# Hybrid decoder: gated linear attention layer, then stick-breaking attention with paged cache

A Trainium2 kernel in Tile, and a series of changes to it. Each change is traced through the code, then its result is given.

The kernel runs two decoder layers over 1024 prompt rows and 64 sample rows: gated linear attention with carried states, then stick-breaking attention, where the sample rows also read paged keys and values. A `Timeline` heap holds callbacks with times, and `line.run()` pops them in time order, which is the written order of the instructions. Projections on PE use activations and weights split into high and low parts (`H`, `HS`, `whi`, `wlo`), and the 64 sample rows carry both parts in one 128-row matmul that `whole_rows` adds up. PSUM holds four tags, `acc`, `z`, `o` and `tr`, with two banks each, while SBUF pools such as `at1` and `at2` are opened and closed along the timeline. `manual_schedule(engines=ENGINES)` fixes the order of PE only; Tile orders the other engines and adds all waits.

## The inputs

The reference program's inputs, by name, type and shape:

~~~text
x_prompt: float32 [1, 1024, 1024]
x_sample: float32 [8, 8, 1024]
state_gla: float32 [1, 8, 4, 128, 256]
cache_k: float32 [1, 20, 128, 16, 64]
cache_v: float32 [1, 20, 128, 16, 64]
page_table: int32 [8, 2]
norm_gain: float32 [2, 1024]
w_in_a: float32 [1, 1024, 3088]
w_alpha_up: float32 [1, 16, 512]
b_alpha: float32 [1, 512]
onorm_a: float32 [1, 256]
w_out_a: float32 [1, 1024, 1024]
w_in_b: float32 [1, 1024, 4096]
qnorm_b: float32 [1, 64]
knorm_b: float32 [1, 64]
sb_bias: float32 [1, 16]
w_out_b: float32 [1, 1024, 1024]
~~~

## The kernel

This version passes the check below.

~~~python
import heapq
from contextlib import ExitStack
import concourse.bass as bass
import concourse.tile as tile
from concourse import mybir
from concourse._compat import with_exitstack
from concourse.masks import make_identity
F32 = mybir.dt.float32
F32R = mybir.dt.float32r
BF = mybir.dt.bfloat16
I32 = mybir.dt.int32
AF = mybir.ActivationFunctionType
OP = mybir.AluOpType
AX = mybir.AxisListType
D = 1024
NK = D // 128
SEQ = 1024
NP = SEQ // 128
NS = 64
NB = 8
TS = 8
GH, DK, DV = 4, 128, 256
RANK = 16
TAU = 16.0
SH, DH = 16, 64
PAIRS = SH // 2
WA = 2 * GH * DK + 2 * GH * DV + RANK
WB = 4 * D
EPS = 1e-6
NEG = -1e30
CH = [(0, 384), (384, 384), (768, 320)]
def cut(base, offset, ap):
    return bass.AP(tensor=base.tensor, offset=base.offset + offset, ap=ap)
ENGINES = {mybir.EngineType.PE}
class Timeline:
    def __init__(self):
        self.heap, self.n, self.now = [], 0, -1e9
    def at(self, time, fn, *args):
        assert time >= self.now, (time, self.now)
        heapq.heappush(self.heap, (time, self.n, fn, args))
        self.n += 1
    def run(self):
        while self.heap:
            self.now, _, fn, args = heapq.heappop(self.heap)
            fn(*args)
class Weight:
    def __init__(self, load):
        self.load, self.first, self.last = load, 1e9, -1e9
        self.hi = self.lo = None
    def use(self, time):
        self.first, self.last = min(self.first, time), max(self.last, time)
@with_exitstack
def tile_hybrid_decoder(ctx, tc, x_prompt, x_sample, state_gla, cache_k, cache_v, page_table,
                        norm_gain, w_in_a, w_alpha_up, b_alpha, onorm_a, w_out_a,
                        w_in_b, qnorm_b, knorm_b, sb_bias, w_out_b,
                        y_p, y_s, st_p, st_s, nk_p, nv_p, nk_s, nv_s):
    nc = tc.nc
    PSUM = bass.MemoryType.PSUM
    const = ctx.enter_context(tc.tile_pool(name="const", bufs=1))
    hpool = ctx.enter_context(tc.tile_pool(name="hpool", bufs=1))
    RING, RAW = 10, 3
    wring = ctx.enter_context(tc.tile_pool(name="wring", bufs=RING))
    wraw = ctx.enter_context(tc.tile_pool(name="wraw", bufs=RAW))
    small = ctx.enter_context(tc.tile_pool(name="small", bufs=4))
    psum = ctx.enter_context(tc.tile_pool(name="psum", bufs=2, space=PSUM))
    dram = ctx.enter_context(tc.tile_pool(name="dram", bufs=1, space=bass.MemoryType.DRAM))
    ctx.enter_context(tc.manual_schedule(engines=ENGINES))
    line = Timeline()
    at = line.at
    pools = {}
    def opened(name, side="left"):
        cm = tc.tile_pool(name=name, bufs=2, side=side, reuse_waits="tile")
        pools[name] = cm.__enter__()
        pools[name, "cm"] = cm
    def closed(name):
        pools.pop((name, "cm")).__exit__(None, None, None)
        del pools[name]
    def sb(pool, name, shape, dtype=F32, bufs=2, tag=None):
        return pools[pool].tile(shape, dtype, name=name, tag=tag or name, bufs=bufs)
    def bank(name):
        return psum.tile([128, 512], F32, name=name)
    def rows(t):
        return 128 if t < NP else NS
    def cols(t):
        return slice(t * 128, t * 128 + rows(t))
    xp = x_prompt.rearrange("b s d -> (b s) d")
    xs = x_sample.rearrange("b s d -> (b s) d")
    yp = y_p.rearrange("b s d -> (b s) d")
    ys = y_s.rearrange("b s d -> (b s) d")
    nkp = nk_p.rearrange("l b s h d -> (l b s) (h d)")
    nvp = nv_p.rearrange("l b s h d -> (l b s) (h d)")
    nks = nk_s.rearrange("l b s h d -> (l b s) (h d)")
    nvs = nv_s.rearrange("l b s h d -> (l b s) (h d)")
    def rowsof(prompt, sample, t):
        return prompt[t * 128:(t + 1) * 128] if t < NP else sample
    o_d = [dram.tile([SEQ + NS, D], F32, name=f"o_d{i}") for i in range(2)]
    x1_d = dram.tile([SEQ + NS, D], F32, name="x1_d")
    H = [hpool.tile([128, NK, SEQ + NS], F32R, name=f"h{i}") for i in range(2)]
    HS = hpool.tile([128, NK, 128], F32R, name="hs")
    def bcast(dst, src, off, n):
        nc.sync.dma_start(dst, cut(src, off, [[0, 128], [1, n]]))
    entries = []
    def load_cols(src, width, k, first, step, segs, n):
        def f(raw):
            nc.sync.dma_start(raw[:, :segs * n].rearrange("p (s n) -> p s n", n=n),
                              cut(src, k * 128 * width + first, [[width, 128], [step, segs], [1, n]]))
            return segs * n
        return f
    def load_qk(h, k):
        def f(raw):
            for i in range(2):
                nc.sync.dma_start(raw[:, i * 256:(i + 1) * 256].rearrange("p (s n) -> p s n", n=128),
                                  cut(w_in_a, (k + i) * 128 * WA + h * DK, [[WA, 128], [GH * DK, 2], [1, 128]]))
            return 512
        return f
    def load_code(raw):
        nc.sync.dma_start(raw[:, :NK * RANK].rearrange("p (k n) -> p k n", n=RANK),
                          cut(w_in_a, WA - RANK, [[WA, 128], [128 * WA, NK], [1, RANK]]))
        return NK * RANK
    def weights(loads):
        got = [Weight(f) for f in loads]
        entries.extend(got)
        return got
    raws = {}
    def fetch(n):
        raw = wraw.tile([128, 512], F32, name="wr")
        raws[n] = raw, entries[n].load(raw)
    def split(n, pool, engine):
        e = entries[n]
        raw, m = raws.pop(n)
        if pool is None:
            e.hi, e.lo = wring.tile([128, 512], F32R, name="whi"), wring.tile([128, 512], F32R, name="wlo")
        else:
            e.hi, e.lo = (sb(pool, f"w{i}{n}", [128, 512], F32R, 1) for i in range(2))
        nc.vector.tensor_copy(e.hi[:, :m], raw[:, :m])
        engine.tensor_sub(e.lo[:, :m], raw[:, :m], e.hi[:, :m])
    def place_weights(own):
        inring, times = [], []
        for n, e in enumerate(entries):
            if n in own:
                pool, s = own[n]
            else:
                pool = None
                s = entries[inring[-RING]].last + 0.01 if len(inring) >= RING else e.first - 2.5
                inring.append(n)
            s = max([s] + [x + 0.002 for x in times[-1:]])
            assert s < e.first - 0.05, (n, s, e.first)
            times.append(s)
            at(s, split, n, pool, nc.vector if n % 3 == 2 else nc.gpsimd)
            at(times[n - RAW] + 0.001 if n >= RAW else -62.5, fetch, n)
    def rsqrt(dst, mean):
        nc.gpsimd.tensor_scalar(mean, mean, EPS, None, op0=OP.add)
        nc.gpsimd.tensor_tensor(dst, mean, half_exp[:mean.shape[0], :mean.shape[1]], op=OP.pow)
    def norm_sum(st, t):
        n = rows(t)
        st["xn"] = sb("mid", "n4", [128, D])
        ms = small.tile([128, 1], F32, name="ms")
        nc.scalar.activation(st["xn"][:n], st["x"][:n], AF.Square, scale=1.0 / 32.0, accum_out=ms[:n])
        st["rs"] = small.tile([128, 1], F32, name="rs")
        rsqrt(st["rs"][:n], ms[:n])
    def norm_mul(st, t, layer):
        n = rows(t)
        nc.vector.scalar_tensor_tensor(st["xn"][:n], st["x"][:n], st["rs"][:n], gain[layer][:n],
                                       op0=OP.mult, op1=OP.mult)
    def to_h(x, t, g, whole=False):
        n = rows(t)
        ks = slice(4 * g, 4 * g + 4)
        tr = psum.tile([128, 4, 128], F32, name="tr")
        for j in range(4):
            nc.tensor.transpose(tr[:, j, :n], x[:n, j * 128:(j + 1) * 128], ident[:n, :n])
        if t < NP:
            hi, lo = H[0][:, ks, cols(t)], H[1][:, ks, cols(t)]
        else:
            hi, lo = HS[:, ks, :NS], HS[:, ks, NS:]
        nc.scalar.activation(hi, tr[:, :, :n], AF.Copy)
        nc.vector.tensor_sub(lo, tr[:, :, :n], hi)
        if whole:
            nc.scalar.activation(H[0][:, ks, cols(t)], hi, AF.Copy)
            nc.vector.tensor_copy(H[1][:, ks, cols(t)], lo)
    def dense(i, t, w, st):
        def mm(k, x, part, first, last):
            if first:
                st["ps"] = bank("acc")
            nc.tensor.matmul(st["ps"], x, w[k].hi if part == 0 else w[k].lo, start=first, stop=last)
        todo = []
        for k in range(NK):
            if t < NP:
                xh, xl = H[0][:, k, cols(t)], H[1][:, k, cols(t)]
                todo += [(k, xh, 0), (k, xh, 1), (k, xl, 0)]
            else:
                todo += [(k, HS[:, k, :], 0), (k, HS[:, k, :], 1)]
        for j, (k, x, part) in enumerate(todo):
            when = i + (j + 0.5) / len(todo)
            w[k].use(when)
            at(when, mm, k, x, part, j == 0, j == len(todo) - 1)
    def dense_t(i0, i1, c0, n, m, w, pick, st, key):
        def mm(e, s, y, part, first, last):
            if first:
                st[key] = bank("acc")
            nc.tensor.matmul(st[key][:m, :n], (e.hi if part == 0 else e.lo)[:, s], y, start=first, stop=last)
        todo = []
        for k in range(NK):
            e, s = pick(w, k)
            yh, yl = H[0][:, k, c0:c0 + n], H[1][:, k, c0:c0 + n]
            todo += [(e, s, yh, 0), (e, s, yl, 0), (e, s, yh, 1)]
        for j, (e, s, y, part) in enumerate(todo):
            when = i0 + (i1 - i0) * (j + 0.5) / len(todo)
            e.use(when)
            at(when, mm, e, s, y, part, j == 0, j == len(todo) - 1)
    def whole_rows(st, pool):
        up = sb(pool, "xr", [128, 512], F32, 3)
        nc.scalar.activation(up[:64], st["ps"][64:128], AF.Copy)
        nc.vector.tensor_add(up[:64], st["ps"][:64], up[:64])
        st["ps"] = up
    ident = const.tile([128, 128], F32, name="ident")
    identb = const.tile([128, 128], BF, name="identb")
    half_exp = const.tile([128, 4], F32, name="half_exp")
    gain = {}
    def load_gain(i):
        gain[i] = sb("mid", "gain", [128, D], F32, 1)
        bcast(gain[i], norm_gain, i * D, D)
    def first_consts():
        nc.scalar.preload_act_table_set("natural_log_exp_and_others")
        make_identity(nc, ident)
        nc.vector.tensor_copy(identb, ident)
        nc.gpsimd.memset(half_exp, -0.5)
    opened("mid", "right")
    opened("l0")
    C0 = {}
    def c0(name, shape, dtype=F32):
        C0[name] = pools["l0"].tile(shape, dtype, name=name, bufs=1)
        return C0[name]
    def l0_consts():
        wup = c0("wup", [RANK, GH * DK])
        nc.sync.dma_start(wup, w_alpha_up[0])
        ba = c0("ba", [128, GH])
        nc.sync.dma_start(ba, cut(b_alpha, 0, [[1, 128], [DK, GH]]))
        bcast(c0("on", [128, DV]), onorm_a, 0, DV)
        cmask = c0("cmask", [128, 128])
        nc.gpsimd.memset(cmask, 1.0)
        nc.gpsimd.affine_select(cmask, cmask, pattern=[[1, 128]], compare_op=OP.is_ge, fill=0.0,
                                base=0, channel_multiplier=-1)
        blk = c0("blk", [64, NB])
        nc.gpsimd.memset(blk, 1.0)
        nc.gpsimd.affine_select(blk, blk, pattern=[[-TS, NB]], compare_op=OP.is_ge, fill=0.0,
                                base=0, channel_multiplier=1)
        nc.gpsimd.affine_select(blk, blk, pattern=[[TS, NB]], compare_op=OP.is_ge, fill=0.0,
                                base=TS - 1, channel_multiplier=-1)
        smask = c0("smask", [64, NB, TS])
        nc.vector.tensor_mul(smask, cmask[:64, :64].rearrange("p (b t) -> p b t", t=TS),
                             blk[:, :, None].to_broadcast([64, NB, TS]))
        for a, step in enumerate((64, 128)):
            for b, (np_, n) in enumerate(((384, 384), (256, 320))):
                r = c0(f"rst{a}{b}", [128, n], BF)
                nc.gpsimd.memset(r, 1.0)
                nc.gpsimd.memset(r[:, :np_].rearrange("p (c s) -> p c s", s=step)[:, :, 0:1], 0.0)
                if b:
                    nc.gpsimd.memset(r[:, 256:].rearrange("p (c s) -> p c s", s=TS)[:, :, 0:1], 0.0)
        nc.gpsimd.memset(c0("qdm", [128, NB * 72]), 0.0)
        c0("aT", [RANK, SEQ + NS])
    at(-70, first_consts)
    at(-69, load_gain, 0)
    at(-40, l0_consts)
    for t in range(NP + 1):
        st = {}
        def load_x(st, t):
            st["x"] = sb("mid", "x4", [128, D], F32, 3)
            nc.sync.dma_start(st["x"][:rows(t)], rowsof(xp, xs, t))
        at(-65 + t if t < 3 else t - 1.9, load_x, st, t)
        at(t + 0.1, norm_sum, st, t)
        at(t + 0.6, norm_mul, st, t, 0)
        for g in range(2):
            at(t + 1.2 + 0.2 * g, lambda st, t, g: to_h(st["xn"][:, g * 512:(g + 1) * 512], t, g, True), st, t, g)
    wcode = weights([load_code])
    codes = [(3.6, 4.6), (7.2, 8.2), (10.2, 11.2)]
    for c, (c_0, n) in enumerate(CH):
        st = {}
        dense_t(*codes[c], c_0, n, RANK, wcode, lambda w, k: (w[0], slice(k * RANK, (k + 1) * RANK)), st, "a")
        def keep_code(st, c_0, n):
            nc.scalar.activation(C0["aT"][:, c_0:c_0 + n], st["a"][:RANK, :n], AF.Copy)
        at(codes[c][1] + 0.03, keep_code, st, c_0, n)
    def decay_logits(st, h, c):
        c_0, n = CH[c]
        pa = bank("z")
        nc.tensor.matmul(pa[:, :n], C0["wup"][:, h * DK:(h + 1) * DK], C0["aT"][:, c_0:c_0 + n],
                         start=True, stop=True)
        st["xb"], st["t1"] = sb("l0", "xb", [128, 384], F32, 1), sb("l0", "t1", [128, 384], F32, 1)
        nc.scalar.activation(st["xb"][:, :n], pa[:, :n], AF.Identity, bias=C0["ba"][:, h:h + 1])
        t1 = st["t1"][:, :n]
        nc.scalar.activation(t1, pa[:, :n], AF.Abs, bias=C0["ba"][:, h:h + 1])
        nc.scalar.activation(t1, t1, AF.Exp, scale=-1.0)
        nc.scalar.activation(t1, t1, AF.Ln, bias=1.0)
    def v3(x, c, s=128):
        return x[:, :c * s].rearrange("p (c s) -> p c s", s=s)
    def decay_sums(st, h, c):
        n, nt, m = CH[c][1], (3, 3, 2)[c], int(c == 2)
        xb, t1 = st["xb"][:, :n], st["t1"]
        nc.vector.scalar_tensor_tensor(xb, xb, 0.0, t1[:, :n], op0=OP.min, op1=OP.subtract)
        b1 = st["e1"] = sb("l0", "e1", [128, 384])
        nc.vector.tensor_tensor_scan(b1[:, :n], C0[f"rst0{m}"][:, :n], xb, 0.0, op0=OP.mult, op1=OP.add)
        nc.vector.tensor_tensor_scan(t1[:, :n], C0[f"rst1{m}"][:, :n], xb, 0.0, op0=OP.mult, op1=OP.add)
        e4 = st["e4"] = sb("l0", "e4", [128, 384])
        e5 = st["e5"] = sb("l0", "e5", [128, 3, 64])
        bt, bh = v3(t1, nt), v3(b1, nt)
        nc.vector.tensor_sub(v3(e4, nt), bt[:, :, 127:].to_broadcast([128, nt, 128]), bt)
        nc.vector.tensor_sub(e5[:, :nt], bh[:, :, 63:64].to_broadcast([128, nt, 64]), bh[:, :, :64])
        if c == 2:
            bs = b1[:, 256:320].rearrange("p (c s) -> p c s", s=TS)
            nc.vector.tensor_sub(e4[:, 256:320].rearrange("p (c s) -> p c s", s=TS),
                                 bs[:, :, TS - 1:].to_broadcast([128, NB, TS]), bs)
    def decay_exps(st, h, c):
        n, nt = CH[c][1], (3, 3, 2)[c]
        e1, e4, e5, t1 = st["e1"], st["e4"], st["e5"], st["t1"]
        e2 = st["e2"] = sb("l0", "e2", [128, 384])
        e3 = st["e3"] = sb("l0", "e3", [128, 3, 64])
        dec = st["dec"] = sb("l0", "dec", [128, 3 + NB], F32, 4)
        nc.scalar.activation(e2[:, :n], e1[:, :n], AF.Exp, scale=-1.0 / TAU)
        nc.scalar.activation(e1[:, :n], e1[:, :n], AF.Exp, scale=1.0 / TAU)
        nc.scalar.activation(e3[:, :nt], v3(t1, nt)[:, :, 64:], AF.Exp, scale=1.0 / TAU)
        nc.scalar.activation(e4[:, :n], e4[:, :n], AF.Exp, scale=1.0 / TAU)
        nc.scalar.activation(e5[:, :nt], e5[:, :nt], AF.Exp, scale=1.0 / TAU)
        nc.vector.tensor_copy(dec[:, :nt], e3[:, :nt, 63])
        if c == 2:
            nc.vector.tensor_copy(dec[:, 3:], e1[:, 256:320].rearrange("p (c s) -> p c s", s=TS)[:, :, TS - 1])
    def q_out(st, h, c):
        n, nt = CH[c][1], (3, 3, 2)[c]
        g = st["g"] = sb("l0", "g", [128, 1536], F32, 3)
        nc.vector.scalar_tensor_tensor(g[:, :n], st["q"][:, :n], DK ** -0.5, st["e1"][:, :n],
                                       op0=OP.mult, op1=OP.mult)
        nc.vector.scalar_tensor_tensor(v3(g[:, 1152:], nt, 64), v3(st["q"], nt)[:, :, 64:], DK ** -0.5,
                                       st["e3"][:, :nt], op0=OP.mult, op1=OP.mult)
    def k_out(st, h, c):
        n, nt = CH[c][1], (3, 3, 2)[c]
        g = st["g"]
        nc.vector.tensor_mul(g[:, 384:384 + n], st["k"][:, :n], st["e2"][:, :n])
        nc.vector.tensor_mul(g[:, 768:768 + n], st["k"][:, :n], st["e4"][:, :n])
        nc.vector.tensor_mul(v3(g[:, 1344:], nt, 64), v3(st["k"], nt)[:, :, :64], st["e5"][:, :nt])
    QK0 = [(5.2, 7.2), (8.2, 10.2), (11.2, 12.8)]
    LA0 = [(4.7, 5.1, 5.5), (8.3, 8.7, 9.1), (11.3, 11.6, 11.9)]
    S = {}
    def gate_a(st, t):
        n = rows(t)
        if t == NP:
            whole_rows(st, "mid")
        ps = st["ps"]
        v = st["v"] = sb("l0", "v", [128, DV], F32, 2)
        nc.scalar.activation(v[:n], ps[:n, :DV], AF.Copy)
        gt = st["gt"] = sb("l0", "gt", [128, DV], F32, 2)
        nc.scalar.activation(gt[:n], ps[:n, DV:], AF.Exp, scale=-1.0)
        nc.scalar.activation(gt[:n], gt[:n], AF.Ln, bias=1.0)
        nc.scalar.activation(gt[:n], gt[:n], AF.Exp, scale=-1.0)
        nc.vector.tensor_mul(gt[:n], gt[:n], ps[:n, DV:])
        nc.gpsimd.tensor_mul(gt[:n], gt[:n], C0["on"][:n])
    def gla_att(st, t):
        g, o = st["g"], (t % 3) * 128
        pat = bank("z")
        att = st["att"] = sb("l0", "att", [128, 128])
        tr = psum.tile([128, 4, 128], F32, name="tr")
        if t < NP:
            o2 = 1344 + (t % 3) * 64
            nc.tensor.matmul(pat[:, :64], g[:, 384 + o:512 + o], g[:, o:o + 64], start=True, stop=True)
            nc.tensor.matmul(pat[:64, 64:128], g[:, o2:o2 + 64], g[:, o + 64:o + 128], start=True, stop=True)
            nc.tensor.matmul(pat[64:, 64:128], g[:, 448 + o:512 + o], g[:, o + 64:o + 128], start=True, stop=True)
            nc.vector.tensor_mul(att, pat[:, :128], C0["cmask"])
            nc.tensor.transpose(tr[:, 0, :], g[:, 768 + o:896 + o], ident)
            ksn = st["ksn"] = sb("l0", "ksn", [128, 128])
            nc.scalar.activation(ksn, tr[:, 0, :], AF.Copy)
        else:
            nc.tensor.matmul(pat[:64, :64], g[:, 384 + o:448 + o], g[:, o:o + 64], start=True, stop=True)
            nc.vector.tensor_mul(att[:64, :64], pat[:64, :64], C0["smask"].rearrange("p b t -> p (b t)"))
            nc.vector.tensor_copy(C0["qdm"].rearrange("p (b s) -> p b s", s=72)[:, :, :TS],
                                  g[:, o:o + 64].rearrange("p (b s) -> p b s", s=TS))
            nc.tensor.transpose(tr[:64, 0, :], g[:, 768 + o:832 + o], ident)
            ksm = st["ksm"] = sb("mid", "x4", [128, D], F32, 3)
            nc.vector.tensor_mul(ksm[:64].rearrange("p (b s) -> p b s", b=NB),
                                 tr[:64, 0:1, :].to_broadcast([64, NB, 128]),
                                 C0["blk"][:, :, None].to_broadcast([64, NB, 128]))
    def gla_state(st, h, t):
        pk = bank("z")
        nc.tensor.matmul(pk[:, :DV], st["ksn"], st["v"], start=True, stop=True)
        st["S"] = S.get(h)
        S[h] = sb("l0", "S", [128, DV], F32, 3)
        if t == 0:
            nc.vector.tensor_copy(S[h], pk[:, :DV])
        else:
            nc.vector.scalar_tensor_tensor(S[h], st["S"], st["dec"][:, t % 3:t % 3 + 1], pk[:, :DV],
                                           op0=OP.mult, op1=OP.add)
        if t == NP - 1:
            nc.sync.dma_start(st_p[0, 0, h], S[h])
    def gla_out(st, h, t):
        g, o = st["g"], (t % 3) * 128
        po = st["po"] = bank("o")
        if t > 0:
            o2 = 1152 + (t % 3) * 64
            nc.tensor.matmul(po[:64, :DV], g[:, o:o + 64], st["S"], start=True, stop=False)
            nc.tensor.matmul(po[64:, :DV], g[:, o2:o2 + 64], st["S"], start=True, stop=False)
        nc.tensor.matmul(po[:, :DV], st["att"], st["v"], start=t == 0, stop=True)
    def load_state(st, h, i):
        x = st[f"s{i}"] = sb("mid", "n4", [128, D])
        nc.sync.dma_start(x.rearrange("p (b v) -> p b v", v=DV),
                          cut(state_gla, h * DK * DV + 4 * i * GH * DK * DV, [[DV, 128], [GH * DK * DV, 4], [1, DV]]))
    def seq_state(st, b):
        return st[f"s{b // 4}"][:, (b % 4) * DV:(b % 4 + 1) * DV]
    def sample_out(st, b0):
        if b0 == 0:
            st["po"] = bank("o")
        for b in range(b0, b0 + 2):
            nc.tensor.matmul(st["po"][:64, :DV], C0["qdm"][:, b * 64:(b + 1) * 64], seq_state(st, b),
                             start=b == 0, stop=False)
        if b0 == NB - 2:
            nc.tensor.matmul(st["po"][:64, :DV], st["att"][:64, :64], st["v"][:64], start=False, stop=True)
    def sample_state(st, h, b):
        pk = bank("z")
        ksm = st["ksm"][:64].rearrange("p (b s) -> p b s", b=NB)
        for i in range(2):
            nc.tensor.matmul(pk[:, i * DV:(i + 1) * DV], ksm[:, b + i], st["v"][:64], start=True, stop=True)
        for i in range(2):
            x = seq_state(st, b + i)
            nc.vector.scalar_tensor_tensor(x, x, st["dec"][:, 3 + b + i:4 + b + i], pk[:, i * DV:(i + 1) * DV],
                                           op0=OP.mult, op1=OP.add)
        if b % 4 == 2:
            i = b // 4
            nc.sync.dma_start(cut(st_s, h * DK * DV + 4 * i * GH * DK * DV, [[DV, 128], [GH * DK * DV, 4], [1, DV]]),
                              st[f"s{i}"].rearrange("p (b v) -> p b v", v=DV))
    def gla_sum(st, t):
        n = rows(t)
        st["og"] = sb("l0", "og", [128, DV])
        ms = small.tile([128, 1], F32, name="ms")
        nc.scalar.activation(st["og"][:n], st["po"][:n, :DV], AF.Square, scale=1.0 / 16.0, accum_out=ms[:n])
        st["rs"] = small.tile([128, 1], F32, name="rs")
        rsqrt(st["rs"][:n], ms[:n])
    def gla_gate(st, t):
        n = rows(t)
        nc.vector.scalar_tensor_tensor(st["og"][:n], st["po"][:n, :DV], st["rs"][:n], st["gt"][:n],
                                       op0=OP.mult, op1=OP.mult)
    def gla_store(st, h, t):
        nc.sync.dma_start(o_d[0][cols(t), h * DV:(h + 1) * DV], st["og"][:rows(t)])
    def load_o(st, t):
        st["x"] = sb("mid", "x4", [128, D], F32, 3)
        nc.sync.dma_start(st["x"][:rows(t)], o_d[0][cols(t)])
    i = 13
    for h in range(GH):
        wqk = weights([load_qk(h, k) for k in range(0, NK, 2)])
        G = []
        for c, (c_0, n) in enumerate(CH):
            st = {}
            G.append(st)
            if h == 0:
                a, b = QK0[c]
                la = LA0[c]
            else:
                a, b = i, i + 1
                la = [i + d for d in ((-1.5, -1.1, -0.7), (-1.5, -1.1, -0.7), (-1.4, -0.9, -0.5))[c]]
                i += 1
            at(la[0], decay_logits, st, h, c)
            at(la[1], decay_sums, st, h, c)
            at(la[2], decay_exps, st, h, c)
            for j, (key, out) in enumerate((("q", q_out), ("k", k_out))):
                lo, hi = a + (b - a) * 0.5 * j, a + (b - a) * 0.5 * (j + 1)
                dense_t(lo, hi, c_0, n, 128, wqk,
                        lambda w, k, j=j: (w[k // 2], slice((k % 2) * 256 + j * 128, (k % 2) * 256 + j * 128 + 128)),
                        st, key)
                at(hi + 0.03, out, st, h, c)
        wvg = weights([load_cols(w_in_a, WA, k, 2 * GH * DK + h * DV, GH * DV, 2, DV) for k in range(NK)])
        for t in range(NP + 1):
            st = {}
            dense(i, t, wvg, st)
            def share(st, cs):
                st.update(g=cs["g"], dec=cs["dec"])
            at(i + 1.02, share, st, G[t // 3])
            at(i + 1.03, gate_a, st, t)
            at(i + 1.2, gla_att, st, t)
            if t < NP:
                at(i + 1.55, gla_state, st, h, t)
                at(i + 1.7, gla_out, st, h, t)
                done = i + 1.95
            else:
                for j in range(2):
                    at(i - 3 + 0.1 * j, load_state, st, h, j)
                for b in range(0, NB, 2):
                    at(i + 1.35 + 0.05 * b, sample_out, st, b)
                    at(i + 1.85 + 0.08 * b, sample_state, st, h, b)
                done = i + 1.9
            at(done, gla_sum, st, t)
            at(done + 0.4, gla_gate, st, t)
            at(done + 0.75, gla_store, st, h, t)
            if h == GH - 1:
                at(i + 3.0, load_o, st, t)
                for g in range(2):
                    at(i + 3.9 + 0.2 * g, lambda st, t, g: to_h(st["x"][:, g * 512:(g + 1) * 512], t, g), st, t, g)
            i += 1
        if h == 0:
            at(14.5, load_gain, 1)
    at(i + 2.2, closed, "l0")
    def load_res(st, t, c, pool, prompt, sample):
        st["xr"] = sb(pool, "xr", [128, 512], F32, 3)
        nc.sync.dma_start(st["xr"][:rows(t)], rowsof(prompt, sample, t)[:, c * 512:(c + 1) * 512])
    def add_res(st, t, pool):
        n = rows(t)
        if t == NP:
            whole_rows(st, pool)
        nc.vector.tensor_add(st["xr"][:n], st["xr"][:n], st["ps"][:n])
    def store_res(st, t, c, prompt, sample):
        nc.sync.dma_start(rowsof(prompt, sample, t)[:, c * 512:(c + 1) * 512], st["xr"][:rows(t)])
    x1p, x1s = x1_d[:SEQ], x1_d[SEQ:]
    for c in range(2):
        w = weights([load_cols(w_out_a, D, k, c * 512, 0, 1, 512) for k in range(NK)])
        for t in range(NP + 1):
            st = {}
            dense(i, t, w, st)
            at(i - 0.3, load_res, st, t, c, "mid", xp, xs)
            at(i + 1.03, add_res, st, t, "mid")
            at(i + 1.25, store_res, st, t, c, x1p, x1s)
            if c == 1:
                def load_x1(st, t):
                    st["x"] = sb("mid", "x4", [128, D], F32, 3)
                    nc.sync.dma_start(st["x"][:rows(t)], x1_d[cols(t)])
                at(i + 1.5, load_x1, st, t)
                at(i + 2.2, norm_sum, st, t)
                at(i + 2.5, norm_mul, st, t, 1)
                for g in range(2):
                    at(i + 2.7 + 0.1 * g, lambda st, t, g: to_h(st["xn"][:, g * 512:(g + 1) * 512], t, g), st, t, g)
            i += 1
    at(i + 1.85, closed, "mid")
    K1 = {}
    def l1_consts():
        opened("keep")
        opened("at1")
        qn = K1["qn"] = const.tile([128, 1], F32, name="qn")
        for j in range(2):
            nc.sync.dma_start(qn[j * 64:(j + 1) * 64], cut(qnorm_b, 0, [[1, 64], [1, 1]]))
        nc.vector.tensor_scalar(qn, qn, DH ** -0.5, None, op0=OP.mult)
        bcast(K1.setdefault("kn", const.tile([128, DH], F32, name="kn")), knorm_b, 0, DH)
        bias = K1["bias"] = const.tile([128, 2, SH], F32, name="bias")
        bcast(bias[:, 0], sb_bias, 0, SH)
        nc.vector.tensor_scalar(bias[:, 1], bias[:, 0], -1.0, None, op0=OP.mult)
        dmask = K1["dmask"] = const.tile([128, 128], BF, name="dmask")
        nc.gpsimd.memset(dmask, 0.0)
        nc.gpsimd.affine_select(dmask, dmask, pattern=[[-1, 128]], compare_op=OP.is_gt, fill=NEG,
                                base=0, channel_multiplier=1)
        for name in ("qTs", "kTs"):
            K1[name] = sb("keep", name, [128, PAIRS, NS], F32, 1)
        for name in ("vs", "gs"):
            K1[name] = sb("keep", name, [64, D], F32, 1)
    def qk_sums(st, p, t):
        n = rows(t)
        if t == NP:
            whole_rows(st, "at1")
        ps = st["ps"]
        sq = sb("at1", "sq", [128, 4, DH], F32, 1)
        q4 = ps[:n, :256].rearrange("p (h d) -> p h d", d=DH)
        nc.scalar.activation(sq[:n], q4, AF.Square, scale=1.0 / 8.0)
        pc = slice(p * 128, (p + 1) * 128)
        if t < NP:
            st["v"], st["gt"] = sb("at1", "v", [128, 128], F32, 9), sb("at1", "gt", [128, 128], F32, 4)
        else:
            st["v"], st["gt"] = K1["vs"][:, pc], K1["gs"][:, pc]
        nc.scalar.activation(st["v"][:n], ps[:n, 256:384], AF.Copy)
        nc.scalar.activation(st["gt"][:n], ps[:n, 384:512], AF.Sigmoid)
        ms = small.tile([128, 4], F32, name="ms4")
        nc.vector.tensor_reduce(ms[:n], sq[:n], axis=AX.X, op=OP.add)
        st["rs"] = small.tile([128, 4], F32, name="rs4")
        rsqrt(st["rs"][:n], ms[:n])
    def qk_scale(st, p, t):
        n, ps, rs = rows(t), st["ps"], st["rs"]
        q4 = ps[:n, :256].rearrange("p (h d) -> p h d", d=DH)
        nc.vector.tensor_mul(st["gt"][:n], st["gt"][:n], ps[:n, 384:512])
        dup = st["dup"] = sb("at1", "dup", [128, 8, DH])
        nc.vector.tensor_mul(dup[:n, :4].rearrange("p (h r) d -> p h r d", r=2),
                             q4[:, :2, None].to_broadcast([n, 2, 2, DH]),
                             rs[:n, :2, None, None].to_broadcast([n, 2, 2, DH]))
        for j in range(2, 4):
            nc.vector.scalar_tensor_tensor(dup[:n, 2 * j:2 * j + 2], q4[:, j:j + 1].to_broadcast([n, 2, DH]),
                                           rs[:n, j:j + 1], K1["kn"][:n, None].to_broadcast([n, 2, DH]),
                                           op0=OP.mult, op1=OP.mult)
    def kv_store(st, p, t):
        n, pc = rows(t), slice(p * 128, (p + 1) * 128)
        nc.sync.dma_start(rowsof(nkp, nks, t)[:, pc], st["dup"][:n, 5:7].rearrange("p a d -> p (a d)"))
        nc.sync.dma_start(rowsof(nvp, nvs, t)[:, pc], st["v"][:n])
    def two(st, n, j):
        return st["dup"][:n, j:j + 2].rearrange("p a d -> p (a d)")
    def qk_t(st, p, t, pair):
        tr = psum.tile([128, 4, 128], F32, name="tr")
        qn = K1["qn"]
        if t == NP:
            for j, x in enumerate((1, 5)):
                nc.tensor.transpose(tr[:, j, :NS], two(st, NS, x), ident[:NS, :NS])
            nc.vector.tensor_scalar(K1["qTs"][:, p], tr[:, 0, :NS], qn, None, op0=OP.mult)
            nc.vector.tensor_copy(K1["kTs"][:, p], tr[:, 1, :NS])
            return
        for j in range(4):
            nc.tensor.transpose(tr[:, j], two(st, 128, 2 * j), ident)
        if t % 4 == 0:
            pair["k"].append([sb("at2", f"k{x}", [128, 2, 512], F32R, 3) for x in range(2)])
        kc = slice((t % 4) * 128, (t % 4) * 128 + 128)
        kh, kl = pair["k"][-1]
        pair["v"].append(st["v"])
        qt = st["qt"] = sb("at1", "qt", [128, 2, 128], F32R, 3)
        nc.scalar.activation(qt, tr[:, 0:2], AF.Copy, scale=qn)
        nc.scalar.activation(kh[:, :, kc], tr[:, 2:4], AF.Copy)
        nc.vector.scalar_tensor_tensor(qt[64:], tr[64:, 0:2], qn[64:], qt[64:], op0=OP.mult, op1=OP.subtract)
        nc.vector.tensor_sub(kl[:, :, kc], tr[:, 2:4], kh[:, :, kc])
    def logits(u, st, p, t, pair, j, half):
        a, b = half * 512, min((t + 1) * 128, half * 512 + 512)
        m, last = b - a, b == (t + 1) * 128
        z = bank("z")
        kh, kl = pair["k"][half]
        nc.tensor.matmul(z[:, :m], st["qt"][:, j], kh[:, j, :m], start=True, stop=False)
        nc.tensor.matmul(z[:, :m], st["qt"][:, j], kl[:, j, :m], start=False, stop=not last)
        if last:
            nc.tensor.matmul(z[:, m - 128:m], identb, K1["dmask"], start=False, stop=True)
        hd = 2 * p + j
        u["om"], u["A"] = sb("at2", "om", [128, 512], F32, 2), sb("at2", "A", [128, 512], F32, 4)
        nc.scalar.activation(u["om"][:, :m], z[:, :m], AF.Sigmoid, scale=-1.0, bias=K1["bias"][:, 1, hd:hd + 1])
        nc.scalar.activation(u["A"][:, :m], z[:, :m], AF.Sigmoid, bias=K1["bias"][:, 0, hd:hd + 1])
    def stick(u, st, t, j, half):
        a, b = half * 512, min((t + 1) * 128, half * 512 + 512)
        m = b - a
        if b == (t + 1) * 128:
            st["run"] = sb("at2", "run", [128, SEQ + 1])
            nc.gpsimd.memset(st["run"][:, b:b + 1], 1.0)
        run = st["run"]
        back = run[:, b - 1::-1] if a == 0 else run[:, b - 1:a - 1:-1]
        rev = u["om"][:, m - 1::-1]
        nc.vector.tensor_tensor_scan(back, rev, rev, run[:, b:b + 1], op0=OP.mult, op1=OP.bypass)
        nc.vector.tensor_mul(u["A"][:, :m], u["A"][:, :m], run[:, a + 1:b + 1])
    def turn(u, st, t, j, half):
        m = min(4, t + 1 - 4 * half)
        tr = psum.tile([128, 4, 128], F32, name="tr")
        for x in range(m):
            nc.tensor.transpose(tr[:, x], u["A"][:, x * 128:(x + 1) * 128], ident)
        u["aT"] = sb("at2", "aT", [128, 4, 128], F32, 3)
        nc.scalar.activation(u["aT"][:, :m], tr[:, :m], AF.Copy)
    def weigh(u, st, t, pair, j, half):
        m = min(4, t + 1 - 4 * half)
        first = half == t // 4
        if first and j == 0:
            st["po"] = bank("o")
        for x in range(m):
            nc.tensor.matmul(st["po"][:, j * 64:(j + 1) * 64], u["aT"][:, x],
                             pair["v"][4 * half + x][:, j * 64:(j + 1) * 64],
                             start=first and x == 0, stop=half == 0 and x == m - 1)
    def gate_b(st):
        st["og"] = sb("at2", "og", [128, 128])
        nc.vector.tensor_mul(st["og"], st["po"][:, :128], st["gt"])
    def store_b(st, p, t):
        nc.sync.dma_start(o_d[1][cols(t), p * 128:(p + 1) * 128], st["og"])
    at(i + 0.95, l1_consts)
    at(i + 1.87, opened, "at2")
    for p in range(PAIRS):
        w = weights([load_cols(w_in_b, WB, k, p * 128, D, 4, 128) for k in range(NK)])
        pair = {"k": [], "v": []}
        for t in range(NP + 1):
            st = {}
            dense(i, t, w, st)
            at(i + 1.02, qk_sums, st, p, t)
            at(i + 1.4, qk_scale, st, p, t)
            at(i + 1.9, qk_t, st, p, t, pair)
            at(i + 2.1, kv_store, st, p, t)
            if t < NP:
                units = [(j, half) for j in range(2) for half in range(t // 4, -1, -1)]
                for x, (j, half) in enumerate(units):
                    u, z0 = {}, i + 2.3 + x / len(units)
                    at(z0, logits, u, st, p, t, pair, j, half)
                    at(z0 + 0.26, stick, u, st, t, j, half)
                    at(z0 + 0.62, turn, u, st, t, j, half)
                    at(z0 + 0.9, weigh, u, st, t, pair, j, half)
                at(z0 + 1.0, gate_b, st)
                at(z0 + 1.4, store_b, st, p, t)
                if p == PAIRS - 1:
                    def load_o1(st, t, g):
                        st[g] = sb("sa" if "sa" in pools else "at1", "oin", [128, 512])
                        nc.sync.dma_start(st[g], o_d[1][cols(t), g * 512:(g + 1) * 512])
                    for g in range(2):
                        at(z0 + 1.8 + 0.4 * g, load_o1, st, t, g)
                        at(z0 + 2.4 + 0.4 * g, lambda st, t, g: to_h(st[g], t, g), st, t, g)
            i += 1
    last = z0 + 1.45
    Z = {}
    def sa_consts():
        closed("at2")
        closed("at1")
        opened("sa")
        wmask = Z["wmask"] = sb("sa", "wmask", [128, 128], BF, 1)
        tpos, tposf = sb("sa", "tpos", [128, 1], I32, 1), sb("sa", "tposf", [128, 1], F32, 1)
        nc.gpsimd.iota(tpos, pattern=[[0, 1]], base=0, channel_multiplier=1)
        nc.vector.tensor_scalar(tpos, tpos, TS - 1, None, op0=OP.bitwise_and)
        nc.vector.tensor_copy(tposf, tpos)
        wcol, wlow = sb("sa", "wcol", [128, 320], F32, 1, "oms")[:, :128], sb("sa", "wlow", [128, 320], F32, 2, "As")[:, :128]
        nc.gpsimd.iota(wcol, pattern=[[1, 128]], base=-56, channel_multiplier=0, allow_small_or_imprecise_dtypes=True)
        nc.vector.tensor_scalar(wlow, wcol, 0.0, None, op0=OP.is_lt)
        nc.vector.scalar_tensor_tensor(wcol, wcol, tposf, wlow, op0=OP.is_ge, op1=OP.add)
        nc.vector.tensor_scalar(wmask, wcol, NEG, None, op0=OP.mult)
        sbias = Z["sbias"] = sb("sa", "sbias", [128, 2], F32, 1)
        nc.sync.dma_start(sbias[:, 0:1], cut(sb_bias, 0, [[1, SH], [0, TS], [1, 1]]))
        nc.vector.tensor_scalar(sbias[:, 1:2], sbias[:, 0:1], -1.0, None, op0=OP.mult)
        Z["pts"] = sb("sa", "pts", [1, 2 * NB], I32, 1)
        nc.sync.dma_start(Z["pts"], cut(page_table, 0, [[0, 1], [1, 2 * NB]]))
        Z["KT"] = sb("sa", "KT", [128, PAIRS, 320], F32, 1)
        nc.vector.tensor_copy(Z["KT"][:, :, 256:], K1["kTs"])
        Z["QB"] = sb("sa", "QB", [128, PAIRS * 144], F32, 1)
        nc.gpsimd.memset(Z["QB"], 0.0)
        Z["oTs"] = sb("sa", "oTs", [128, PAIRS, NS], F32, 1)
    ck = cache_k.rearrange("o n p h d -> (o n) p (h d)")
    cv = cache_v.rearrange("o n p h d -> (o n) p (h d)")
    n_phys = ck.shape[0]
    def load_k(u, b):
        u["r"], u["k"] = [], []
        for j in range(2):
            r = nc.sync.value_load(Z["pts"][0:1, 2 * b + j:2 * b + j + 1], min_val=0, max_val=n_phys - 1)
            u["k"].append(sb("sa", "kp", [128, D]))
            nc.sync.dma_start(u["k"][j], ck[bass.ds(r, 1)].rearrange("o p f -> (o p) f"))
            u["r"].append(r)
    def load_v(u):
        u["v"] = []
        for j in range(2):
            u["v"].append(sb("sa", "vp", [128, D]))
            nc.sync.dma_start(u["v"][j], cv[bass.ds(u["r"][j], 1)].rearrange("o p f -> (o p) f"))
    def turn_k(u, j, g):
        tr = psum.tile([128, 4, 128], F32, name="tr")
        for x in range(4):
            nc.tensor.transpose(tr[:, x], u["k"][j][:, (4 * g + x) * 128:(4 * g + x + 1) * 128], ident)
        dst = Z["KT"][:, 4 * g:4 * g + 4, j * 128:(j + 1) * 128]
        if g == 0:
            nc.scalar.activation(dst, tr, AF.Copy)
        else:
            nc.vector.tensor_copy(dst, tr)
    def spread_q(b):
        for j in range(2):
            rr = slice(64 * j, 64 * j + 64)
            nc.vector.tensor_copy(Z["QB"].rearrange("p (a s) -> p a s", s=144)[rr, :, j * TS:(j + 1) * TS],
                                  K1["qTs"][rr, :, b * TS:(b + 1) * TS])
    def logits_s(u, b, p):
        if p == 0:
            u["z"] = bank("z")
        z = u["z"]
        nc.tensor.matmul(z[:, :320], Z["QB"][:, p * 128:(p + 1) * 128], Z["KT"][:, p], start=p == 0, stop=False)
        if p == PAIRS - 1:
            nc.tensor.matmul(z[:, 256:320], identb, Z["wmask"][:, 56 - TS * b:120 - TS * b], start=False, stop=True)
            u["om"], u["A"] = sb("sa", "oms", [128, 320], F32, 1), sb("sa", "As", [128, 320])
            nc.scalar.activation(u["om"], z[:, :320], AF.Sigmoid, scale=-1.0, bias=Z["sbias"][:, 1:2])
            nc.scalar.activation(u["A"], z[:, :320], AF.Sigmoid, bias=Z["sbias"][:, 0:1])
    def stick_s(u):
        run = sb("sa", "runs", [128, 321], F32, 1)
        nc.gpsimd.memset(run[:, 320:], 1.0)
        nc.vector.tensor_tensor_scan(run[:, 319::-1], u["om"][:, 319::-1], u["om"][:, 319::-1], 1.0,
                                     op0=OP.mult, op1=OP.bypass)
        nc.vector.tensor_mul(u["A"], u["A"], run[:, 1:])
    def turn_s(u):
        tr = psum.tile([128, 4, 128], F32, name="tr")
        for j in range(2):
            nc.tensor.transpose(tr[:, j], u["A"][:, j * 128:(j + 1) * 128], ident)
        nc.tensor.transpose(tr[:64, 2], u["A"][:, 256:], ident)
        u["aT"] = sb("sa", "aTs", [128, 3, 128])
        nc.scalar.activation(u["aT"][:, :2], tr[:, :2], AF.Copy)
        nc.vector.tensor_copy(u["aT"][:64, 2], tr[:64, 2])
    def weigh_s(u, b, p):
        if p == 0:
            u["po"] = bank("o")
        po, aT = u["po"], u["aT"]
        pc, oc = slice(p * 128, (p + 1) * 128), slice(p * 16, (p + 1) * 16)
        for j in range(2):
            nc.tensor.matmul(po[:, oc], u["v"][j][:, pc], aT[:, j, oc], start=j == 0, stop=False)
        nc.tensor.matmul(po[:, oc], K1["vs"][:, pc], aT[:64, 2, oc], start=False, stop=True)
        if p == PAIRS - 1:
            for j in range(2):
                rr = slice(64 * j, 64 * j + 64)
                nc.vector.tensor_copy(Z["oTs"][rr, :, b * TS:(b + 1) * TS],
                                      po[rr, :128].rearrange("p (a s) -> p a s", s=16)[:, :, j * TS:(j + 1) * TS])
    def gate_s(st, g):
        if g == 0:
            st["x"] = sb("sa", "kp", [128, D])
        tr = psum.tile([128, 4, 128], F32, name="tr")
        for x in range(4):
            nc.tensor.transpose(tr[:64, x], Z["oTs"][:, 4 * g + x], ident)
        s = slice(g * 512, (g + 1) * 512)
        nc.vector.tensor_mul(st["x"][:64, s], tr[:64].rearrange("p a d -> p (a d)"), K1["gs"][:, s])
    at(last, sa_consts)
    EVERY = 1.4
    for b in range(NB):
        u, s0 = {}, last + 0.3 + EVERY * b
        at(s0 - 0.25, load_k, u, b)
        for j in range(2):
            for g in range(2):
                at(s0 + 0.5 + 0.2 * j + 0.1 * g, turn_k, u, j, g)
        at(s0 + 0.6, spread_q, b)
        for p in range(PAIRS):
            at(s0 + 1.0 + 0.06 * p, logits_s, u, b, p)
            at(s0 + 2.35 + 0.05 * p, weigh_s, u, b, p)
        at(s0 + 1.45, load_v, u)
        at(s0 + 1.75, stick_s, u)
        at(s0 + 2.1, turn_s, u)
    s1 = s0 + 2.9
    st = {}
    for g in range(2):
        at(s1 + 0.1 * g, gate_s, st, g)
        at(s1 + 0.3 + 0.1 * g, lambda st, g: to_h(st["x"][:, g * 512:(g + 1) * 512], NP, g), st, g)
    ws = []
    own = {}
    for c in range(2):
        ws.append(weights([load_cols(w_out_b, D, k, c * 512, 0, 1, 512) for k in range(NK)]))
    for j in range(2, NK):
        own[len(entries) - NK + j] = ("sa", last + 0.05)
    steps = [(c, t) for c in range(2) for t in range(NP)]
    for x, (c, t) in enumerate(steps + [(0, NP), (1, NP)]):
        if t == NP and c == 0:
            i = max(i, s1 + 0.6)
        st = {}
        dense(i, t, ws[c], st)
        pool = "sa" if i + 1 > last else "at1"
        at(i + 0.6, lambda *a: load_res(*a, "sa" if "sa" in pools else "at1", x1p, x1s), st, t, c)
        at(i + 1.03, lambda *a: add_res(*a, "sa" if "sa" in pools else "at1"), st, t)
        at(i + 1.25, store_res, st, t, c, yp, ys)
        i += 1
    place_weights(own)
    line.run()
    closed("sa")
    closed("keep")
_INS = ['x_prompt', 'x_sample', 'state_gla', 'cache_k', 'cache_v', 'page_table', 'norm_gain', 'w_in_a',
        'w_alpha_up', 'b_alpha', 'onorm_a', 'w_out_a', 'w_in_b', 'qnorm_b', 'knorm_b', 'sb_bias', 'w_out_b']
_OUTS = [((1, 1024, 1024), 'float32'), ((8, 8, 1024), 'float32'), ((1, 1, 4, 128, 256), 'float32'),
         ((1, 8, 4, 128, 256), 'float32'), ((1, 1, 1024, 16, 64), 'float32'), ((1, 1, 1024, 16, 64), 'float32'),
         ((1, 8, 8, 16, 64), 'float32'), ((1, 8, 8, 16, 64), 'float32')]
def kernel(**inputs):
    import numpy as _np
    import concourse.bacc as _bacc
    import concourse.tile as _tile
    from concourse import mybir as _mybir
    from concourse.bass_utils import run_bass_kernel_spmd as _run
    nc = _bacc.Bacc("TRN2", target_bir_lowering=False, num_devices=1)
    arrays, args = {}, []
    for name in _INS:
        a = _np.ascontiguousarray(inputs[name])
        arrays[f"in_{name}_dram"] = a
        args.append(nc.dram_tensor(f"in_{name}_dram", a.shape, _mybir.dt.from_np(a.dtype), kind="ExternalInput").ap())
    for i, (shape, dtype) in enumerate(_OUTS):
        dt = _mybir.dt.from_np(_np.dtype(dtype))
        args.append(nc.dram_tensor(f"out_{i}_dram", shape, dt, kind="ExternalOutput").ap())
    with _tile.TileContext(nc) as tc:
        tile_hybrid_decoder(tc, *args)
    r = _run(nc, [arrays], core_ids=[0])
    return tuple(r.results[0][f"out_{i}_dram"] for i in range(len(_OUTS)))
~~~

## The check

Each version is built for the chip and then run in the instruction-level simulator with its race detector on. The run must end, and the outputs must be finite and agree with the reference within bounds. A version can fail by a data race (a PSUM bank conflict among them), a semaphore race, a deadlock, NaN or inf, wrong values, a read of memory that it has not written, or a refusal by the build. The simulator fills memory that was never written with NaN and refuses most reads of bytes that still belong to an earlier tile. Tile gives a tile its slot at its first write; tiles of one tag take their slots in the order in which the code first writes them, while other ready work may be reordered; a deadlock over slots is found when the kernel is built.

## Change 1, to the kernel above

~~~diff
--- before.py
+++ after.py
@@ -31,7 +31,6 @@
 CH = [(0, 384), (384, 384), (768, 320)]
 def cut(base, offset, ap):
     return bass.AP(tensor=base.tensor, offset=base.offset + offset, ap=ap)
-ENGINES = {mybir.EngineType.PE}
 class Timeline:
     def __init__(self):
         self.heap, self.n, self.now = [], 0, -1e9
@@ -64,7 +63,7 @@
     small = ctx.enter_context(tc.tile_pool(name="small", bufs=4))
     psum = ctx.enter_context(tc.tile_pool(name="psum", bufs=2, space=PSUM))
     dram = ctx.enter_context(tc.tile_pool(name="dram", bufs=1, space=bass.MemoryType.DRAM))
-    ctx.enter_context(tc.manual_schedule(engines=ENGINES))
+    ctx.enter_context(tc.manual_schedule())
     line = Timeline()
     at = line.at
     pools = {}
@@ -220,7 +219,6 @@
         gain[i] = sb("mid", "gain", [128, D], F32, 1)
         bcast(gain[i], norm_gain, i * D, D)
     def first_consts():
-        nc.scalar.preload_act_table_set("natural_log_exp_and_others")
         make_identity(nc, ident)
         nc.vector.tensor_copy(identb, ident)
         nc.gpsimd.memset(half_exp, -0.5)
@@ -630,7 +628,10 @@
         for x in range(m):
             nc.tensor.transpose(tr[:, x], u["A"][:, x * 128:(x + 1) * 128], ident)
         u["aT"] = sb("at2", "aT", [128, 4, 128], F32, 3)
-        nc.scalar.activation(u["aT"][:, :m], tr[:, :m], AF.Copy)
+        if (t + half) % 2:
+            nc.scalar.activation(u["aT"][:, :m], tr[:, :m], AF.Copy)
+        else:
+            nc.vector.tensor_copy(u["aT"][:, :m], tr[:, :m])
     def weigh(u, st, t, pair, j, half):
         m = min(4, t + 1 - 4 * half)
         first = half == t // 4
~~~

The change places every engine, not only PE, under `manual_schedule`, removes `preload_act_table_set` from `first_consts`, and splits the `aT` copy in `turn` between ScalarE and VectorE by the parity of `t + half`. Two things are to be checked: whether every slot wait is released by instructions earlier in code order on all engines, and whether each `activation` runs with its table set loaded without the explicit preload.

With no `engines`, every engine keeps the order in which `line.run()` pops. `xr` has three slots: around `c` 0, `t` 8, starting at i, `load_res` fills one at i-0.3, the next step's load one at i+0.7 and `up` one at i+1.03, while the tile of `t` 7 is stored at i+0.25. `acc` has two: in the second layer a tile begun after i is last read by i+1.4, in `qk_scale`, and the second one after it begins after i+2; a first-layer tile is read 0.03 after its interval ends, before the second one after it begins. `aT` has three: `turn` at z0+0.62, `weigh` at z0+0.9, units at least 0.25 apart. `place_weights` splits into a reused ring slot at least 0.01 after its old entry's last use. For these tags each release is popped before the wait on it.

The removed line names no tile. `Sigmoid` in `qk_sums` and `logits` has no preload line; the Trainium skill, page "ScalarE: Activation LUTs", says a back-end pass puts a table load before each activation that needs one. VectorE may read fp32 PSUM, and its copies fill the same `u["aT"][:, :m]` that `weigh` reads.

Verdict: it passes the check.

Result: the version passed the check.

## Change 2, on top of change 1

~~~diff
--- before.py
+++ after.py
@@ -31,6 +31,7 @@
 CH = [(0, 384), (384, 384), (768, 320)]
 def cut(base, offset, ap):
     return bass.AP(tensor=base.tensor, offset=base.offset + offset, ap=ap)
+ENGINES = {mybir.EngineType.PE}
 class Timeline:
     def __init__(self):
         self.heap, self.n, self.now = [], 0, -1e9
@@ -63,7 +64,7 @@
     small = ctx.enter_context(tc.tile_pool(name="small", bufs=4))
     psum = ctx.enter_context(tc.tile_pool(name="psum", bufs=2, space=PSUM))
     dram = ctx.enter_context(tc.tile_pool(name="dram", bufs=1, space=bass.MemoryType.DRAM))
-    ctx.enter_context(tc.manual_schedule())
+    ctx.enter_context(tc.manual_schedule(engines=ENGINES))
     line = Timeline()
     at = line.at
     pools = {}
@@ -209,8 +210,9 @@
     def whole_rows(st, pool):
         up = sb(pool, "xr", [128, 512], F32, 3)
         nc.scalar.activation(up[:64], st["ps"][64:128], AF.Copy)
-        nc.vector.tensor_add(up[:64], st["ps"][:64], up[:64])
-        st["ps"] = up
+        nat = sb(pool, "xr", [128, 512], F32, 3)
+        nc.vector.tensor_add(nat[:64], st["ps"][:64], up[:64])
+        st["ps"] = nat
     ident = const.tile([128, 128], F32, name="ident")
     identb = const.tile([128, 128], BF, name="identb")
     half_exp = const.tile([128, 4], F32, name="half_exp")
~~~

The change limits `manual_schedule` to PE again and makes `whole_rows` write its sum to a second `xr` tile, `nat`, instead of in place in `up`. Two things are to be checked: whether `nat` can get one of the three `xr` slots in `add_res` while `up` and tiles from `load_res` are live, and whether every reader of `st["ps"]` stays within `nat[:64]` before its slot is reused.

Step `c` 0, `t` 8 starts at i. The `xr` tiles near it are first written in this order: its residual at i-0.3, the residual of `c` 1, `t` 0 at i+0.7, then `up` and `nat` at i+1.03. The first three fill the three slots. `up` and the first residual are held until `nat` exists, so `nat` needs the second residual gone. That tile waits only for its own `add_res` and `store_res`. PE fills its accumulator in the second `acc` bank, since the bank of `t` 7 was read at i+0.03. VectorE is not in `ENGINES`, so this add may run before the add into `nat`; the store then frees a slot. The next residual, at i+1.7, follows `nat` in the tag's order and cannot take it. Elsewhere at most one residual meets `up` and `nat`.

`nat[:64]` is written over all 512 columns. `gate_a`, `qk_sums`, `qk_scale` and `add_res` read `st["ps"][:n]` with `n` 64 at `t == NP`, and a tile's release depends on all its accessors.

Verdict: it passes the check.

Result: the version passed the check.

## Change 3, on top of change 1

~~~diff
--- before.py
+++ after.py
@@ -670,11 +670,11 @@
                 at(z0 + 1.4, store_b, st, p, t)
                 if p == PAIRS - 1:
                     def load_o1(st, t, g):
-                        st[g] = sb("sa" if "sa" in pools else "at1", "oin", [128, 512])
-                        nc.sync.dma_start(st[g], o_d[1][cols(t), g * 512:(g + 1) * 512])
+                        st["x"] = sb("sa" if "sa" in pools else "at1", "oin", [128, 512])
+                        nc.sync.dma_start(st["x"], o_d[1][cols(t), g * 512:(g + 1) * 512])
                     for g in range(2):
                         at(z0 + 1.8 + 0.4 * g, load_o1, st, t, g)
-                        at(z0 + 2.4 + 0.4 * g, lambda st, t, g: to_h(st[g], t, g), st, t, g)
+                        at(z0 + 2.4 + 0.4 * g, lambda st, t, g: to_h(st["x"], t, g), st, t, g)
             i += 1
     last = z0 + 1.45
     Z = {}
~~~

The change makes `load_o1` store both half-row tiles under the single key `st["x"]`, which the following `to_h` lambda reads in place of `st[g]`. Two things are to be checked: whether the two `oin` slots are released in time for the following loads in `at1` and `sa`, and whether `st["x"]` names the tile loaded for the same `g` when each `to_h` call runs.

`oin` has two slots per pool. For one `t`, `load_o1` writes the `g` 0 tile at z0+1.8 and the `g` 1 tile at z0+2.2; the `to_h` calls are popped at z0+2.4 and z0+2.8. The next `t` comes at least 1 later, so its loads stand at z0+2.8 or later and z0+3.2 or later. The first takes the slot of the `g` 0 tile, which nothing reads; the second follows both `to_h` calls. The slots suffice.

`st` is one dict per `t`, shared by both `g`. At z0+1.8 `st["x"]` is the tile of columns 0 to 511; at z0+2.2 it is rebound to the tile of columns 512 to 1023. The lambda looks the key up when popped, so `to_h` for `g` 0, at z0+2.4, transposes the second tile into `H` chunks 0 to 3, and `g` 1 puts the same tile into chunks 4 to 7. Every prompt row meets `w_out_b` with its second half twice and its first half lost, so `y_p` is wrong. The sample rows come from `gate_s` through `HS` and are untouched.

Verdict: it gives wrong values.

Result: the version gave wrong values.

~~~text
output 0 (1, 1024, 1024): relative error 1.766e-01 (under 2e-2 is asked for); farthest at (0, 104, 644): 4.727019309997559 for 1.6708996295928955
output 1 (8, 8, 1024): relative error 2.840e-05 (under 2e-2 is asked for); farthest at (2, 4, 172): -1.6140425205230713 for -1.6114418506622314
output 2 (1, 1, 4, 128, 256): relative error 2.504e-06 (under 2e-2 is asked for); farthest at (0, 0, 3, 62, 102): -2.6617372035980225 for -2.6617929935455322
output 3 (1, 8, 4, 128, 256): relative error 1.816e-06 (under 2e-2 is asked for); farthest at (0, 2, 1, 43, 128): 16.407472610473633 for 16.407575607299805
output 4 (1, 1, 1024, 16, 64): relative error 4.421e-06 (under 2e-2 is asked for); farthest at (0, 0, 884, 13, 47): -2.504631996154785 for -2.5048766136169434
[cut]
~~~

## Change 4, on top of change 1

~~~diff
--- before.py
+++ after.py
@@ -31,6 +31,7 @@
 CH = [(0, 384), (384, 384), (768, 320)]
 def cut(base, offset, ap):
     return bass.AP(tensor=base.tensor, offset=base.offset + offset, ap=ap)
+ENGINES = {mybir.EngineType.PE}
 class Timeline:
     def __init__(self):
         self.heap, self.n, self.now = [], 0, -1e9
@@ -63,7 +64,7 @@
     small = ctx.enter_context(tc.tile_pool(name="small", bufs=4))
     psum = ctx.enter_context(tc.tile_pool(name="psum", bufs=2, space=PSUM))
     dram = ctx.enter_context(tc.tile_pool(name="dram", bufs=1, space=bass.MemoryType.DRAM))
-    ctx.enter_context(tc.manual_schedule())
+    ctx.enter_context(tc.manual_schedule(engines=ENGINES))
     line = Timeline()
     at = line.at
     pools = {}
~~~

The change passes `engines=ENGINES` to `manual_schedule` again, so that only PE keeps the written order and the other engines are scheduled by Tile. Two things are to be checked: whether the fixed PE order can be met with the slots of `acc`, `z`, `tr` and `aT` when other engines' work is reordered, and whether each `weigh` reads `aT` only after the engine chosen in `turn` has written it.

PE writes only PSUM: `acc`, `z`, `o` and `tr`, two banks each, eight in all. Readers of `z` and `tr` stand in the callback that fills the tile, except `u["z"]` in `logits_s`, from s0+1.0 to s0+1.42, with its successor at s0+2.4. In the second layer an `acc` tile begun after i is read by i+1.4, and the second one after it begins past i+2; a first-layer one is read 0.03 after its interval ends, before the second one after it begins. `aT` has three slots: written at z0+0.62, read at z0+0.9, the fourth tile no sooner than z0+1.37. First writes within a tag keep the written order, and in that order no tag above outgrows its slots. The earliest unfinished instruction always has a slot of these tags, so reordered ScalarE and VectorE work closes no circle over them.

`turn` takes one branch by `(t + half) % 2`: odd is ScalarE, even is VectorE. Both copy fp32 `tr[:, :m]` to `u["aT"][:, :m]`, and `weigh` computes the same `m` and reads `u["aT"][:, x]` below it. Tile records this read after write and makes PE wait for the engine that wrote; parity only selects which engine.

Verdict: it passes the check.

Result: the version passed the check.

## Change 5, to the kernel above

~~~diff
--- before.py
+++ after.py
@@ -210,8 +210,9 @@
     def whole_rows(st, pool):
         up = sb(pool, "xr", [128, 512], F32, 3)
         nc.scalar.activation(up[:64], st["ps"][64:128], AF.Copy)
-        nc.vector.tensor_add(up[:64], st["ps"][:64], up[:64])
-        st["ps"] = up
+        nat = sb(pool, "xr", [128, 512], F32, 3)
+        nc.vector.tensor_add(nat[:64], st["ps"][:64], up[:64])
+        st["ps"] = nat
     ident = const.tile([128, 128], F32, name="ident")
     identb = const.tile([128, 128], BF, name="identb")
     half_exp = const.tile([128, 4], F32, name="half_exp")
~~~

The change makes `whole_rows` write the sum of the two PSUM halves into a new `xr` tile, `nat`, and return that tile through `st["ps"]` in place of `up`. Two things are to be checked: whether `nat` keeps its data until the last read in `gate_a`, `qk_scale` or `add_res`, and whether the three `xr` slots suffice when `load_res` tiles, `up` and `nat` are live together.

`nat[:64]` gets all 512 columns from one `tensor_add`. `gate_a` reads it in the same callback, `qk_scale` reads it 0.38 after `qk_sums`, and `add_res` adds it to the residual next. All of them use `[:n]` with `n` 64. A tile's release depends on all its accessors, so no later `xr` write lands on `nat` before these reads.

`xr` has three slots. Most calls find at most one residual beside `up` and `nat`; for `gate_a` of the last head it is the first output step's load. The exception is `c` 0, `t` 8, starting at i: residuals at i-0.3 and i+0.7 and `up` fill all three, and `nat` waits. The residual of i+0.7 belongs to `c` 1, `t` 0. Its add needs only that step's accumulator, which PE builds in the `acc` bank that `t` 7 left. `manual_schedule(engines=ENGINES)` fixes PE alone, so VectorE may do that add ahead of the one into `nat`. `store_res` then frees the slot, and `nat`, next in the tag's order, takes it.

Verdict: it passes the check.

Result: the version passed the check.
